# Forming part of the output projection's summed weight blocks with plain sync-queue loads and a VectorE add, and rearranging the tiles that hold them

A Trainium2 kernel in Tile, reviewed for correctness before it was run.

## The reference

~~~python
import jax, jax.numpy as jnp
from jax import lax
import numpy as np
D_MODEL = 1024
BATCH = 1
SEQ = 512
DEPTH = 1
MEM_LEN = 256
MIX_WIDTH = D_MODEL
HGRN_WIDTH = MIX_WIDTH // 2
MLSTM_WIDTH = MIX_WIDTH - HGRN_WIDTH
HGRN_HEADS = 4
HGRN_HEAD_DIM = HGRN_WIDTH // HGRN_HEADS
MLSTM_HEADS = 4
MLSTM_HEAD_DIM = MLSTM_WIDTH // MLSTM_HEADS
CONV_WIDTH = 5
XATTN_HEADS = 4
XATTN_HEAD_DIM = D_MODEL // XATTN_HEADS
D_FF = 4 * D_MODEL
CHUNK = 64
NORM_EPS = 1e-6
MLSTM_FGATE_BIAS = 3.0
IN_SPLITS = (HGRN_WIDTH, HGRN_WIDTH, HGRN_WIDTH, HGRN_WIDTH, HGRN_WIDTH,
             MLSTM_WIDTH, MLSTM_WIDTH, MLSTM_WIDTH, MLSTM_WIDTH,
             MLSTM_HEADS, MLSTM_HEADS, MLSTM_HEADS, MLSTM_HEADS)
D_IN = 5 * HGRN_WIDTH + 4 * MLSTM_WIDTH + 4 * MLSTM_HEADS
kernel_name = "bidir_hgrn2_mlstm_hybrid_encoder"
def rmsnorm(x, g):
    x32 = x.astype(jnp.float32)
    y = x32 * lax.rsqrt(jnp.mean(x32 * x32, axis=-1, keepdims=True) + NORM_EPS)
    return (y * g.astype(jnp.float32)).astype(x.dtype)
def head_rmsnorm(h, g, n_heads):
    b, s, w = h.shape
    h32 = h.astype(jnp.float32).reshape(b, s, n_heads, w // n_heads)
    h32 = h32 * lax.rsqrt(jnp.mean(h32 * h32, axis=-1, keepdims=True) + NORM_EPS)
    return (h32.reshape(b, s, w) * g.astype(jnp.float32)).astype(h.dtype)
def split_cols(t, sizes):
    idx = np.cumsum(np.array(sizes))[:-1].tolist()
    return jnp.split(t, idx, axis=-1)
def to_heads(t, n_heads):
    b, s, w = t.shape
    return t.reshape(b, s, n_heads, w // n_heads).transpose(0, 2, 1, 3)
def from_heads(t):
    b, h, s, d = t.shape
    return t.transpose(0, 2, 1, 3).reshape(b, s, h * d)
def to_chunks(t):
    b, h, s = t.shape[:3]
    t = t.reshape(b, h, s // CHUNK, CHUNK, *t.shape[3:])
    return jnp.moveaxis(t, 2, 0)
def from_chunks(t):
    t = jnp.moveaxis(t, 0, 2)
    b, h, n, c = t.shape[:4]
    return t.reshape(b, h, n * c, *t.shape[4:])
def flip_seq(t):
    return jnp.flip(t, axis=2)
def hgrn2_scan(q, k, v, log_f):
    b, h, _, dk = q.shape
    dv = v.shape[-1]
    tril = jnp.tril(jnp.ones((CHUNK, CHUNK), dtype=bool))
    def step(state, xs):
        qc, kc, vc, lfc = xs
        cum = jnp.cumsum(lfc, axis=-2)
        o_inter = jnp.einsum('bhtd,bhde->bhte', qc * jnp.exp(cum), state)
        diff = cum[:, :, :, None, :] - cum[:, :, None, :, :]
        decay = jnp.exp(jnp.where(tril[:, :, None], diff, -jnp.inf))
        scores = jnp.einsum('bhtd,bhsd,bhtsd->bhts', qc, kc, decay)
        o_intra = jnp.einsum('bhts,bhse->bhte', scores, vc)
        cum_last = cum[:, :, -1:, :]
        k_dec = kc * jnp.exp(cum_last - cum)
        state = (jnp.exp(cum_last[:, :, 0, :])[..., None] * state
                 + jnp.einsum('bhsd,bhse->bhde', k_dec, vc))
        return state, o_inter + o_intra
    s0 = jnp.zeros((b, h, dk, dv), jnp.float32)
    xs = tuple(to_chunks(t.astype(jnp.float32)) for t in (q, k, v, log_f))
    _, o = lax.scan(step, s0, xs)
    return from_chunks(o)
def mlstm_scan(q, k, v, ig, log_fg):
    b, h, _, d = q.shape
    tril = jnp.tril(jnp.ones((CHUNK, CHUNK), dtype=bool))
    def step(carry, xs):
        c_st, n_st, m = carry
        qc, kc, vc, igc, lfc = xs
        cum = jnp.cumsum(lfc, axis=-1)
        log_d = cum[..., :, None] - cum[..., None, :] + igc[..., None, :]
        log_d = jnp.where(tril, log_d, -jnp.inf)
        log_inter = cum + m[..., None]
        m_t = jnp.maximum(jnp.max(log_d, axis=-1), log_inter)
        d_mat = jnp.exp(log_d - m_t[..., None])
        w_inter = jnp.exp(log_inter - m_t)
        scores = jnp.einsum('bhtd,bhsd->bhts', qc, kc) * d_mat
        num = (jnp.einsum('bhts,bhse->bhte', scores, vc)
               + w_inter[..., None] * jnp.einsum('bhtd,bhde->bhte', qc, c_st))
        den = jnp.sum(scores, axis=-1) + w_inter * jnp.einsum('bhtd,bhd->bht', qc, n_st)
        h_out = num / jnp.maximum(jnp.abs(den), jnp.exp(-m_t))[..., None]
        cum_last = cum[..., -1]
        log_w = cum_last[..., None] - cum + igc
        m_new = jnp.maximum(cum_last + m, jnp.max(log_w, axis=-1))
        carry_w = jnp.exp(cum_last + m - m_new)
        k_w = kc * jnp.exp(log_w - m_new[..., None])[..., None]
        c_st = carry_w[..., None, None] * c_st + jnp.einsum('bhsd,bhse->bhde', k_w, vc)
        n_st = carry_w[..., None] * n_st + jnp.sum(k_w, axis=-2)
        return (c_st, n_st, m_new), h_out
    init = (jnp.zeros((b, h, d, d), jnp.float32),
            jnp.zeros((b, h, d), jnp.float32),
            jnp.zeros((b, h), jnp.float32))
    xs = tuple(to_chunks(t.astype(jnp.float32)) for t in (q, k, v, ig, log_fg))
    _, hs = lax.scan(step, init, xs)
    return from_chunks(hs)
def layer_lower_bounds(logits):
    p = jax.nn.softmax(logits.astype(jnp.float32), axis=1)
    c = jnp.cumsum(p, axis=1)
    return c - c[:, :1]
def lower_bounded_log_forget(z, lb):
    z = z.astype(jnp.float32)
    return jnp.logaddexp(jnp.log(lb), jnp.log1p(-lb) + jax.nn.log_sigmoid(z))
def centred_dwconv(x, w, b):
    y = lax.conv_general_dilated(
        x, w[:, None, :], window_strides=(1,),
        padding=[(CONV_WIDTH // 2, CONV_WIDTH // 2)],
        dimension_numbers=('NWC', 'WIO', 'NWC'),
        feature_group_count=x.shape[-1])
    return y + b
def token_mixer(xn, w_in, b_in, lb_fwd, lb_bwd, conv_w, conv_b, hgrn_g, mlstm_g, w_out):
    proj = xn @ w_in + b_in
    (h_q, h_f_fwd, h_f_bwd, h_i, h_g,
     m_q, m_k, m_v, m_o,
     m_ig_fwd, m_ig_bwd, m_fg_fwd, m_fg_bwd) = split_cols(proj, IN_SPLITS)
    q_h = to_heads(jax.nn.silu(h_q), HGRN_HEADS)
    v_h = to_heads(h_i, HGRN_HEADS)
    lf_fwd = to_heads(lower_bounded_log_forget(h_f_fwd, lb_fwd), HGRN_HEADS)
    lf_bwd = to_heads(lower_bounded_log_forget(h_f_bwd, lb_bwd), HGRN_HEADS)
    k_fwd = -jnp.expm1(lf_fwd)
    k_bwd = -jnp.expm1(lf_bwd)
    o_h = (hgrn2_scan(q_h, k_fwd, v_h, lf_fwd)
           + flip_seq(hgrn2_scan(flip_seq(q_h), flip_seq(k_bwd), flip_seq(v_h), flip_seq(lf_bwd))))
    hgrn_out = head_rmsnorm(from_heads(o_h).astype(xn.dtype), hgrn_g, HGRN_HEADS) * jax.nn.silu(h_g)
    qk = jax.nn.silu(centred_dwconv(jnp.concatenate([m_q, m_k], axis=-1), conv_w, conv_b))
    m_q, m_k = jnp.split(qk, 2, axis=-1)
    q_m = to_heads(m_q, MLSTM_HEADS)
    k_m = to_heads(m_k, MLSTM_HEADS) * (MLSTM_HEAD_DIM ** -0.5)
    v_m = to_heads(m_v, MLSTM_HEADS)
    ig_fwd = jnp.swapaxes(m_ig_fwd, 1, 2).astype(jnp.float32)
    ig_bwd = jnp.swapaxes(m_ig_bwd, 1, 2).astype(jnp.float32)
    lfg_fwd = jax.nn.log_sigmoid(jnp.swapaxes(m_fg_fwd, 1, 2).astype(jnp.float32))
    lfg_bwd = jax.nn.log_sigmoid(jnp.swapaxes(m_fg_bwd, 1, 2).astype(jnp.float32))
    h_m = (mlstm_scan(q_m, k_m, v_m, ig_fwd, lfg_fwd)
           + flip_seq(mlstm_scan(flip_seq(q_m), flip_seq(k_m), flip_seq(v_m),
                                 flip_seq(ig_bwd), flip_seq(lfg_bwd))))
    mlstm_out = head_rmsnorm(from_heads(h_m).astype(xn.dtype), mlstm_g, MLSTM_HEADS) * jax.nn.sigmoid(m_o)
    return jnp.concatenate([hgrn_out, mlstm_out], axis=-1) @ w_out
def cross_attention(xn, memn, w_q, w_kv, w_o):
    b, s, _ = xn.shape
    q = (xn @ w_q).reshape(b, s, XATTN_HEADS, XATTN_HEAD_DIM)
    k, v = jnp.split(memn @ w_kv, 2, axis=-1)
    k = k.reshape(b, -1, XATTN_HEADS, XATTN_HEAD_DIM)
    v = v.reshape(b, -1, XATTN_HEADS, XATTN_HEAD_DIM)
    scores = jnp.einsum('bqhd,bkhd->bhqk', q, k).astype(jnp.float32) * (XATTN_HEAD_DIM ** -0.5)
    p = jax.nn.softmax(scores, axis=-1).astype(v.dtype)
    o = jnp.einsum('bhqk,bkhd->bqhd', p, v).reshape(b, s, D_MODEL)
    return o @ w_o
def squared_relu_mlp(xn, w_up, w_down):
    return jnp.square(jax.nn.relu(xn @ w_up)) @ w_down
def setup_inputs(seed: int = 0) -> dict:
    key = jax.random.key(seed)
    ks = jax.random.split(key, 20)
    def nrm(k, shape, scale):
        return jax.random.normal(k, shape, jnp.float32) * scale
    def gain(k, shape):
        return 1.0 + 0.05 * jax.random.normal(k, shape, jnp.float32)
    fgate_offset = jnp.concatenate([jnp.zeros((D_IN - 2 * MLSTM_HEADS,), jnp.float32),
                                    jnp.full((2 * MLSTM_HEADS,), MLSTM_FGATE_BIAS, jnp.float32)])
    return {
        "x": nrm(ks[0], (BATCH, SEQ, D_MODEL), 1.0),
        "mem": nrm(ks[1], (BATCH, MEM_LEN, D_MODEL), 1.0),
        "norm_mix": gain(ks[2], (DEPTH, D_MODEL)),
        "norm_xattn": gain(ks[3], (DEPTH, D_MODEL)),
        "norm_mem": gain(ks[4], (DEPTH, D_MODEL)),
        "norm_mlp": gain(ks[5], (DEPTH, D_MODEL)),
        "norm_final": gain(ks[6], (D_MODEL,)),
        "w_in": nrm(ks[7], (DEPTH, D_MODEL, D_IN), D_MODEL ** -0.5),
        "b_in": nrm(ks[8], (DEPTH, D_IN), 0.02) + fgate_offset,
        "hgrn_lb_logits": nrm(ks[9], (2, DEPTH, HGRN_WIDTH), 0.5),
        "hgrn_norm": gain(ks[10], (DEPTH, HGRN_WIDTH)),
        "mlstm_conv_w": nrm(ks[11], (DEPTH, CONV_WIDTH, 2 * MLSTM_WIDTH), CONV_WIDTH ** -0.5),
        "mlstm_conv_b": nrm(ks[12], (DEPTH, 2 * MLSTM_WIDTH), 0.02),
        "mlstm_norm": gain(ks[13], (DEPTH, MLSTM_WIDTH)),
        "w_out": nrm(ks[14], (DEPTH, MIX_WIDTH, D_MODEL), MIX_WIDTH ** -0.5),
        "w_xq": nrm(ks[15], (DEPTH, D_MODEL, D_MODEL), D_MODEL ** -0.5),
        "w_xkv": nrm(ks[16], (DEPTH, D_MODEL, 2 * D_MODEL), D_MODEL ** -0.5),
        "w_xo": nrm(ks[17], (DEPTH, D_MODEL, D_MODEL), D_MODEL ** -0.5),
        "w_up": nrm(ks[18], (DEPTH, D_MODEL, D_FF), D_MODEL ** -0.5),
        "w_down": nrm(ks[19], (DEPTH, D_FF, D_MODEL), D_FF ** -0.5),
    }
def reference(x, mem, norm_mix, norm_xattn, norm_mem, norm_mlp, norm_final, w_in, b_in,
              hgrn_lb_logits, hgrn_norm, mlstm_conv_w, mlstm_conv_b, mlstm_norm, w_out,
              w_xq, w_xkv, w_xo, w_up, w_down):
    lb = layer_lower_bounds(hgrn_lb_logits)
    for l in range(DEPTH):
        x = x + token_mixer(rmsnorm(x, norm_mix[l]), w_in[l], b_in[l], lb[0, l], lb[1, l],
                            mlstm_conv_w[l], mlstm_conv_b[l], hgrn_norm[l], mlstm_norm[l], w_out[l])
        x = x + cross_attention(rmsnorm(x, norm_xattn[l]), rmsnorm(mem, norm_mem[l]),
                                w_xq[l], w_xkv[l], w_xo[l])
        x = x + squared_relu_mlp(rmsnorm(x, norm_mlp[l]), w_up[l], w_down[l])
    return rmsnorm(x, norm_final)
_drawn_inputs = setup_inputs
def setup_inputs(seed=0):
    import zlib
    import numpy as np
    out = dict(_drawn_inputs(seed))
    spreads = {}
    factors = {'norm_xattn': 8.0,
     'norm_mem': 8.0,
     'hgrn_norm': 2.713,
     'mlstm_conv_b': 8.0,
     'mlstm_norm': 3.136,
     'norm_mlp': 6.197}
    for name, (base, spread) in spreads.items():
        noise = np.random.default_rng([zlib.crc32(name.encode()), seed]).standard_normal(out[name].shape)
        drawn = base * np.exp(spread * noise) if base else spread * noise
        out[name] = __import__('jax').numpy.asarray(drawn.astype(out[name].dtype))
    for name, factor in factors.items():
        out[name] = (out[name] * factor).astype(out[name].dtype)
    return out
~~~

## The kernel before

This version passed the check below.

Parts that the change does not touch are left out, as marked.

~~~python
from contextlib import ExitStack
from itertools import chain
import numpy as np
import concourse.bass as bass
import concourse.tile as tile
from concourse import mybir
from concourse._compat import with_exitstack
F32 = mybir.dt.float32
F32R = mybir.dt.float32r
U8 = mybir.dt.uint8
AF = mybir.ActivationFunctionType
ALU = mybir.AluOpType
AX = mybir.AxisListType
PSUM = bass.MemoryType.PSUM
P = 128
S = 512
D = 1024
M = 256
KT = D // P
NT = S // P
NH = 4
EPS = 1e-6
NEG = -1.0e30
KSCALE = float(128 ** -0.5)
XSCALE = float(256 ** -0.5)
V_XATTN, V_MEM, V_MLP = 0, 8, 16
V_Q, V_FF, V_FB, V_G = 24, 28, 32, 36
V_MQK, V_MO, V_GATE = 40, 48, 52
V_HN, V_MN = 53, 57
V_CW, V_CB, V_LB = 61, 101, 109
NV = 117
C_ID, C_MF, C_MB, C_SEL, NC1 = 0, 128, 256, 384, 392
C_INC, C_SUF, C_ISUF, C_PRE, C_ONE = 0, 128, 256, 384, 512
NC_ = NC1 + 640
LEVELS = (1, 2, 4, 8, 16, 32, 64)
# ... lines 36 to 60 left out
SEQ = _split_order()
SIDX = {key: i for i, key in enumerate(SEQ)}
NSTREAM = len(SEQ) - 12
@with_exitstack
def trunk(ctx: ExitStack, tc: tile.TileContext, x, mem, wpk, vec, cst, lmask, rmask, rows, out):
    nc = tc.nc
    big = ctx.enter_context(tc.tile_pool(name="big", bufs=1))
    sb = ctx.enter_context(tc.tile_pool(name="sb", bufs=1))
    psm = ctx.enter_context(tc.tile_pool(name="psm", bufs=4, space=PSUM))
    pss = ctx.enter_context(tc.tile_pool(name="pss", bufs=4, space=PSUM))
# ... lines 71 to 75 left out
    def T(tag, w, bufs, dt=F32):
        return (sb if w == 516 else big).tile([P, w], dt, tag=tag, name=nm(tag), bufs=bufs)
    def mmb():
        return psm.tile([P, 512], F32, tag="mm", name=nm("mm"))
    def smb():
        return pss.tile([P, 512], F32, tag="sm", name=nm("sm"))
    def tiny(w):
        return sb.tile([P, w], F32, tag=f"tiny{w}", name=nm("tiny"), bufs=2 if w == 8 else 6)
# ... lines 84 to 86 left out
    A16 = lambda: T("as", 2560, 2)
    A4 = lambda dt=F32: T("a4", 1024, 10, dt)
    T2 = lambda: T("t2", 516, 5)
    G4 = lambda dt=F32: T("gate", 1024, 2, dt)
    RG = lambda: T("rg", 1024, 1)
    VV = lambda: T("vv", 516, 8)
    XT = lambda: [T("xT", 4096, 2, F32R) for _ in range(2)]
    YT1 = lambda dt=F32R: T("yT", 1024, 8, dt)
    hl = lambda t: (t[:, 0:512], t[:, 512:1024])
    cs = sb.tile([P, NC1], F32, name="cs")
    vc = sb.tile([P, NV], F32, name="vc")
    NLV = len(LEVELS) - 1
    lm = sb.tile([P, NLV * 64], U8, name="lm")
# ... lines 100 to 104 left out
    misc = sb.tile([P, 64], F32, name="misc")
# ... lines 106 to 113 left out
    def behind(a, b):
        tc.add_manual_dep(a.ins, b.ins.name, mybir.DependencyInfo(mybir.DependencyClass.NoSync, mybir.DependencyReason.DATA),
                          reason="order of an engine")
    def load_x(t):
        nc.sync.dma_start(out=xtile[t], in_=x[t * P:t * P + P, :])
    row_load = nc.scalar.dma_start(out=grow1[96:97, :], in_=rows[0:1, :])
    load_x(0)
# ... lines 121 to 134 left out
    def small_setup():
        lmf = A4()
        nc.sync.dma_start(out=vc, in_=vec)
        nc.sync.dma_start(out=lmf[:, 0:len(LEVELS) * P], in_=lmask)
        for j in range(2):
            a = lmf[64 * j:64 * j + 64, 64 * j:NLV * P]
# ... lines 141 to 153 left out
    selr = sb.tile([P, 8], F32R, name="selr")
# ... lines 155 to 183 left out
    def load(i):
        if i >= NSTREAM or i in st_tiles:
            return
        t = T("st", 1024, 3)
        nc.sync.dma_start(out=t, in_=wpk[i])
        st_tiles[i] = t
    def split(i):
# ... lines 191 to 207 left out
    def mm3(ps, ah, al, bh, bl, first, last):
        pe.matmul(ps, lhsT=ah, rhs=bh, start=first, stop=False)
        pe.matmul(ps, lhsT=ah, rhs=bl, start=False, stop=False)
        pe.matmul(ps, lhsT=al, rhs=bh, start=False, stop=last)
    def xk(tiles, n=512):
        o = []
# ... lines 214 to 218 left out
    def proj_d(mat, c0, xs, n=512, count=2):
        for j in range(count):
# ... lines 221 to 228 left out
            tick()
    def proj_t(mat, k0, c0, xs, ntile=4, pre=None, late=False):
        acc = [mmb() for _ in range(ntile)]
        def part(t, q, w):
# ... lines 233 to 260 left out
    load(3)
    junk, junk0 = xT[1][:, 0:1025], G4()
    rx, tp = {}, {}
    def x_stat(t):
# ... lines 265 to 292 left out
    ET = mybir.EngineType
# ... lines 294 to 341 left out
    def bias_row(i):
        b = T2()
        nc.sync.dma_start(out=b[:, 0:512], in_=rows[1 + i // 2:2 + i // 2, (i % 2) * 512:(i % 2) * 512 + 512].to_broadcast([P, 512]))
        return b
    bvh = bias_row(0)
# ... lines 347 to 353 left out
    ys = [None] * 8
    def hgrn_evac(p, which, psums, st):
        for j, ps in psums:
            h = 2 * p + j
            if which == 0:
# ... lines 359 to 362 left out
                v.scalar_tensor_tensor(out=qt[:, 0:512], in0=ps, scalar=bq, in1=sg[:, 0:512], op0=ALU.add, op1=ALU.mult)
                st[h] = {"q": qt}
            else:
                dr = which - 1
                s_ = st[h]
                if dr == 0:
                    s_["f"], s_["k"] = A4(), A4()
                z = slice(dr * 512, dr * 512 + 512)
                c = dr * 4 + h
# ... lines 372 to 378 left out
    def hgrn_pair(p):
        hs = (2 * p, 2 * p + 1)
        q, f, k = [[hst[h][n] for h in hs] for n in ("q", "f", "k")]
        q2 = [A4(), A4()]
        A = [A16(), A16()]
        D = A[0][:, 2048:2560]
# ... lines 385 to 393 left out
        def scores(ps, rhs):
            for j in range(2):
                for w in range(4):
                    for i in range(2):
# ... lines 398 to 400 left out
                        if ready[1] is not None and j == w == i == 0:
                            for o in ready[1]:
                                tc.add_manual_dep(mm.ins, o.ins.name,
# ... lines 404 to 447 left out
        for j in range(2):
            for dr in range(2):
                ps = smb()
                for i in range(2):
                    if dr == 0:
                        pe.matmul(ps[:, i * 256:i * 256 + 256], lhsT=k[j][:, i * P:i * P + P], rhs=q2[j][:, 768:1024], start=True, stop=True)
                    else:
                        pe.matmul(ps[:, i * 256:i * 256 + 256], lhsT=k[j][:, 768 + i * P:768 + i * P + P], rhs=q2[j][:, 0:256], start=True, stop=True)
                dst = ap(A[j], 256, [512, 2], [1, 256]) if dr == 0 else ap(A[j], 1024, [512, 2], [1, 256])
                sc.activation(dst, ps[:, :].rearrange("p (i t) -> p i t", t=256), AF.Copy)
            yield
        outs = []
# ... lines 460 to 516 left out
    def mix_start():
        for p in range(4):
# ... lines 519 to 523 left out
            split_out(*s3, e[:, 0:256])
            sta_m[p].update(P1=tuple(t[:, 0:256] for t in ys[p]), P7=s3)
    def mix_forms():
        while mixT and formers:
# ... lines 528 to 545 left out
            sta_m[p].update(P2=(yh[:, 0:256], yl[:, 0:256]), P4=(yh[:, 256:512], yl[:, 256:512]))
            for u, nme in ((0, "P5"), (256, "P6")):
                sta_m[p][nme] = (ya[:, u:u + 256], ya[:, 512 + u:768 + u])
    ml = {}
    def gates_proj():
# ... lines 551 to 553 left out
        for k in range(8):
            z = slice(k * P, k * P + P)
            pe.matmul(ps, lhsT=gh[:, z], rhs=xs[k][0], start=k == 0, stop=False)
            pe.matmul(ps, lhsT=gh[:, z], rhs=xs[k][1], start=False, stop=k == 7)
        grow = A4()
        sc.activation(grow[:, 0:512], ps, AF.Identity, bias=vc[:, V_GATE:V_GATE + 1])
        ml["grow"] = grow
    def gates_chain():
# ... lines 562 to 565 left out
        gt = sb.tile([P, 64], F32, name="gt")
# ... lines 567 to 586 left out
        for _ in range(4):
            yield
        tri = A4()
        nc.sync.dma_start(out=tri[:, 0:640], in_=cst[:, NC1:NC_])
        pb = smb()
        for i, c in enumerate((C_INC, C_SUF, C_ISUF, C_PRE, C_ONE)):
            pe.matmul(pb[:, i * 32:i * 32 + 32], lhsT=tri[:, c:c + P], rhs=lf, start=True, stop=True)
        bd = sb.tile([P, 128], F32, name="bd")
# ... lines 595 to 609 left out
        yield
        lp = A4()
        gp.memset(lp[:, 0:512], 0.0)
        for dr in range(2):
# ... lines 614 to 621 left out
        rm = lp[:, 512:1024]
        nc.sync.dma_start(out=rm[0:64, 0:512], in_=rmask)
        yield
        fm = A4()
        Fr, mr = fm[:, 0:512], fm[:, 512:1024]
        gp.memset(Fr[0:64, 0:512], 0.0)
# ... lines 628 to 644 left out
        em = sb.tile([P, 32], F32, name="em")
# ... lines 646 to 648 left out
        ar = big.tile([P, 512], F32R, name="ar")
# ... lines 650 to 737 left out
    def hgrn_proj(p):
        for which, g in enumerate((0, 512, 1024)):
            for j, ps in enumerate(proj_d("in", g + 256 * p, xs)):
                hgrn_evac(p, which, [(j, ps)], hst)
    def gate_proj(c0, bcol, silu, buf=G4):
        gt = buf()
        for j, ps in enumerate(proj_d("in", c0, xs)):
            g = gt[:, j * 512:j * 512 + 512]
            b = vc[:, bcol + j:bcol + j + 1]
            sc.activation(g, ps, AF.Sigmoid, bias=b)
            if silu:
                v.scalar_tensor_tensor(out=g, in0=ps, scalar=b, in1=g, op0=ALU.add, op1=ALU.mult)
        return gt
    def qk_proj(p):
        for isk in range(2):
            for j, ps in enumerate(proj_d("in", 2560 + 512 * isk + 256 * p, xs)):
                conv_evac(2 * p + j, isk, ps)
                yield
    def hgrn_gate(p):
        gt = gate_proj(2048 + 256 * p, V_G + 2 * p, True)
        for j in range(2):
            hst[2 * p + j]["gate"] = gt[:, j * 512:j * 512 + 512]
    def hgrn_start(p):
        chains.append(hgrn_pair(p))
    def mlstm_start(p, gt):
        for j in range(2):
            chains.append(mlstm_chain(2 * p + j, gt[:, j * 512:j * 512 + 512]))
    gates_proj()
    chains.append(gates_chain())
    hgrn_proj(0)
    hgrn_start(0)
    hgrn_gate(0)
    hgrn_proj(1)
    hgrn_gate(1)
    until_scored(0)
    pace[0] = 3
    hgrn_start(1)
    list(qk_proj(0))
    rate[0] = 2
    mv_proj()
    mo0 = gate_proj(4096, V_MO, False, RG)
    rate[0] = 1
    mo1 = gate_proj(4352, V_MO + 2, False)
    mt = [A4(), A4()]
    for t in range(2):
        a = mt[t]
        nc.sync.dma_start(out=a, in_=mem[t * P:t * P + P, :])
        s2_ = tiny(2)
        for c in range(2):
            jk = smb()
            sc.activation(jk, a[:, c * 512:c * 512 + 512], AF.Square, accum_out=s2_[:, c:c + 1])
        ss = tiny(1)
        v.tensor_tensor(out=ss, in0=s2_[:, 0:1], in1=s2_[:, 1:2], op=ALU.add)
        r, _ = rstd_of(ss, 1, D)
        v.tensor_scalar(out=a, in0=a, scalar1=r, scalar2=None, op0=ALU.mult)
    until_scored(1)
    mlstm_start(0, mo0)
    memT = [A4(F32R) for _ in range(4)]
    ms = [(memT[k // 2][:, (k % 2) * 512:(k % 2) * 512 + 256], memT[k // 2][:, (k % 2) * 512 + 256:(k % 2) * 512 + 512])
          for k in range(8)]
    for k in range(8):
        ps = smb()
        for t in range(2):
            pe.transpose(ps[:, t * P:t * P + P], mt[t][:, k * P:k * P + P], ident)
        g = vc[:, V_MEM + k:V_MEM + k + 1]
        hi, lo = ms[k]
        sc.activation(hi, ps[:, 0:256], AF.Copy, scale=g)
        v.scalar_tensor_tensor(out=lo, in0=ps[:, 0:256], scalar=g, in1=hi.bitcast(F32), op0=ALU.mult, op1=ALU.subtract)
    list(qk_proj(1))
    x2T = XT()
    mixT += x2T
    mix_start()
    mix_forms()
    mlstm_start(1, mo1)
    kT = [A4(F32R) for _ in range(4)]
    for i in range(4):
        for j, ps in enumerate(proj_d("kv", 256 * i, ms, 256)):
            split_out(kT[i][:, j * 512:j * 512 + 256], kT[i][:, j * 512 + 256:j * 512 + 512], ps[:, :256])
    mvx = {}
    for c in range(2):
        for t, ps in proj_t("kv", 0, 1024 + 512 * c, ms, 2):
            d = A4(F32R)
            split_out(d[:, 0:512], d[:, 512:1024], ps)
            mvx[t, c] = d
    ORDER = ("P1", "P2", "P6", "P5", "P7", "P3", "P4")
    LATE = [(p, g) for p in ORDER[2:] for g in range(2)]
    JOBS = {f: [("P1", 0), ("P2", 0), ("P1", 1), ("P2", 1)] + LATE for f in range(4)}
    JOBS[-2] = JOBS[-1] = [(p, g) for p in ("P1", "P7", "P2", "P5", "P6", "P3", "P4") for g in range(2)]
    jobs_hl, sums, q_made, waiting = {}, {}, [None], []
    def block(f, g, kh, c):
        return SIDX["t", "down" if f >= 0 else "xo" if f == -1 else "out", max(f, 0) * 8 + 2 * g + 4 * kh, 512 * c]
    def sum_loads(f, names):
        parts = {"T2": ((0, 1), (1, 1), (0, 0)), "U": ((0, 1), (0, 0)), "T3": ((0, 1), (1, 1))}
        for nme in names:
            if nme == "T3":
                t2 = [G4()[:, :] for _ in range(2)]
            else:
                t = A16()
                t2 = [t[:, g * 1024:g * 1024 + 1024] for g in range(2)]
            for g in range(2):
                sums[f, nme, g] = t2[g]
        return [add_block(sums[f, nme, g], block(f, g, *parts[nme][i]), i > 0)
                for i in range(3) for nme in names for g in range(2) if i < len(parts[nme])]
    def add_block(dst, idx, accumulate=True):
        kw = dict(accum_op=ALU.add) if accumulate else {}
        return gp.dma_start(out=dst, in_=wpk[idx], **kw)
    PLAIN = {"P1": (0, 0), "P2": (1, 0), "P3": (1, 1)}
    SUMS = {f: {"P6": "T2", "P5": "U", "P7": "T3", "P4": "T2"} for f in range(4)}
    SUMS[-2] = SUMS[-1] = {"P6": "T3", "P5": "U", "P7": "T3", "P4": "T3"}
    def job(f, n):
        if n >= len(JOBS[f]):
            if f == -2:
                split(SIDX["d", "xq", 0, 0] + n - len(JOBS[f]))
            elif f < 3:
                split(SIDX["d", "up", 0, 1024 * (f + 1)] + n - len(JOBS[f]))
            return None
        p, g = JOBS[f][n]
        if p in PLAIN:
            i = block(f, g, *PLAIN[p])
            split(i)
            return hl_tiles[i]
        if (f, n) not in jobs_hl:
            s_ = sums[f, SUMS[f][p], g]
            hi, lo = T("wh", 1024, 3, F32R), T("wl", 1024, 3, F32R)
            made = split_out(hi, lo, s_)
            if f == -1 and n == 2:
                for a, b in zip(made, q_made[0]):
                    behind(a, b)
            jobs_hl[f, n] = (hi, lo)
            if f < 0 and p == "P7":
                later = lambda: add_block(s_, block(f, g, 0, 0))
                if f == -2:
                    waiting.append(later)
                else:
                    later()
            if p == "P6":
                add_block(s_, block(f, g, 1, 0))
        return jobs_hl[f, n]
    INTO = {"P1": [(0, 0, 1)], "P2": [(0, 0, 1)], "P5": [(2, 1, 1)], "P6": [(0, 1, -1)], "P3": [(0, 1, 1)], "P7": [(2, 1, -1)],
            "P4": [(2, 0, 1)]}
    INTO = {f: INTO for f in range(4)}
    INTO[-2] = INTO[-1] = {**INTO[0], "P6": [(2, 1, -1), (0, 1, -1)], "P7": [(2, 1, -1), (2, 0, 1)]}
    LAST = {f: {("P2", 0, 0), ("P3", 0, 1), ("P4", 2, 0), ("P7" if f >= 0 else "P6", 2, 1)} for f in JOBS}
    def by_blocks(f, sta, banks, done, ready=None, after=None):
        user = {"P1": 0, "P2": 1, "P5": 2, "P6": 0, "P3": 2, "P7": 0 if f >= 0 else 3, "P4": 0}
        opens = {"P1", "P2", "P5"} if f >= 0 else {"P1", "P2", "P5", "P7"}
        held = {}
        def product(p, g, u, w, first, end):
            for k in range(2):
                ah, al = [t[:, u * P:u * P + P] for t in sta[2 * g + k][p]]
                bh, bl = [t[:, k * 512:k * 512 + 512] for t in w]
                new = first and k == 0 and p in opens
                fl = dict(skip_group_check=True)
                ps = held[user[p]][u]
                pe.matmul(ps, lhsT=ah, rhs=bh, start=new, stop=False, **fl)
                pe.matmul(ps, lhsT=ah, rhs=bl, start=False, stop=False, **fl)
                pe.matmul(ps, lhsT=al, rhs=bh, start=False, stop=end and k == 1, **fl)
            if after is not None:
                after()
        def ahead(n):
            with tc.high_priority():
                for m in range(n, n + 3):
                    job(f, m)
                i = max(hl_tiles)
                for m in range(i + 1, i + 4):
                    load(m)
            if n == 8 and 0 <= f < 3:
                sum_loads(f + 1, ("U", "T3"))
            return job(f, n)
        def finished(p, u):
            for t0, c, sign in INTO[f][p]:
                done(t0 + u, c, held[user[p]][u], sign, (p, t0, c) in LAST[f])
        n = 0
        while n < len(JOBS[f]):
            p, g = JOBS[f][n]
            if ready is not None:
                ready(p, g)
            if user[p] not in held:
                held[user[p]] = banks[user[p]]()
            if p == "P4":
                ws = [ahead(n), ahead(n + 1)]
                for u in range(2):
                    for g in range(2):
                        product(p, g, u, ws[g], False, g == 1)
                    finished(p, u)
                n += 2
                continue
            w = ahead(n)
            for u in range(2):
                product(p, g, u, w, g == 0, g == 1)
                if g == 1:
                    finished(p, u)
            n += 1
    sm2, mm2 = (lambda: [smb(), smb()]), (lambda: [mmb(), mmb()])
    xr = {}
    def load_xr(c):
        for t in range(4):
            xr[t, c] = VV()[:, 0:512]
            nc.sync.dma_start(out=xr[t, c], in_=x[t * P:t * P + P, c * 512:c * 512 + 512])
    load_xr(0)
    sum_loads(-2, ("T3",))
    def stats(ssum, t, c):
        junk = T2()
        return sc.activation(junk[:, 0:512], xr[t, c], AF.Square, accum_out=ssum[:, 2 * t + c:2 * t + c + 1])
    def rstd_tok(st, n=1.0):
        s4 = tiny(4)
        v.tensor_tensor(out=s4[:, :].unsqueeze(2), in0=ap(st, 0, [2, 4], [1, 1]), in1=ap(st, 1, [2, 4], [1, 1]), op=ALU.add)
        ms_ = tiny(4)
        v.tensor_scalar(out=ms_, in0=s4, scalar1=1.0 / D, scalar2=EPS, op0=ALU.mult, op1=ALU.add)
        return ms_
    st1 = misc[:, 26:34]
    last_add = [None]
    def residual(st, dst, gcol, waits):
        whole = []
        def add(t, c, ps, sign, last):
            z = xr[t, c]
            last_add[0] = v.tensor_tensor(out=z, in0=z, in1=ps, op=ALU.add if sign > 0 else ALU.subtract)
            if last:
                stats(st, t, c)
                if t % 2:
                    whole.append([waits[t - 1, c], t - 1, c])
        def turn_two(t, c):
            for k0 in (0, 2):
                ps = smb()
                for k in range(2):
                    for u in range(2):
                        pe.transpose(ps[:, k * 256 + u * P:k * 256 + u * P + P], xr[t + u, c][:, (k0 + k) * P:(k0 + k) * P + P], ident)
                for k in range(2):
                    kk, z = k0 + k, ps[:, k * 256:k * 256 + 256]
                    g = vc[:, gcol + 4 * c + kk:gcol + 4 * c + kk + 1]
                    hi = dst[c][:, kk * 1024 + t * P:kk * 1024 + t * P + 256]
                    lo = dst[c][:, kk * 1024 + 512 + t * P:kk * 1024 + 512 + t * P + 256]
                    sc.activation(hi, z, AF.Copy, scale=g)
                    v.scalar_tensor_tensor(out=lo, in0=z, scalar=g, in1=hi.bitcast(F32), op0=ALU.mult, op1=ALU.subtract)
        def after():
            for w in list(whole):
                w[0] -= 1
                if w[0] < 0:
                    whole.remove(w)
                    turn_two(w[1], w[2])
        def last_pair():
            turn_two(*whole.pop(0)[1:])
            assert not whole
        return add, after, last_pair
    def first_two(key, xs_, last_pair):
        i0 = SIDX[key]
        for j in range(2):
            split(i0 + j)
        w = [hl_tiles[i0 + j] for j in range(2)]
        for j in range(2, 5):
            load(i0 + j)
        two = [mmb(), mmb()]
        for half in (4, 0):
            for j in range(2):
                for k in range(half, half + 4):
                    z = slice(k * P, k * P + P)
                    mm3(two[j], w[j][0][:, z], w[j][1][:, z], xs_[k][0], xs_[k][1], k == 4, k == 3)
                    if j == 0 and k == 7:
                        last_pair()
                        with tc.high_priority():
                            behind(split(i0 + 2), last_add[0])
        return two
    add_1, after_1, last_1 = residual(st1, x2T, V_XATTN, {(0, 0): 14, (2, 1): 2, (0, 1): 1, (2, 0): 0})
    parts, fixed = [0], ExitStack()
    def mix_ready(p, g):
        if (p, g) == ("P1", 1):
            for g_ in range(2):
                sums[-2, "U", g_] = A4()[:, :]
                nc.sync.dma_start(out=sums[-2, "U", g_], in_=wpk[block(-2, g_, 0, 1)])
        if (p, g) == ("P7", 1):
            while len(valued) < 4:
                tick1()
            load_xr(1)
        if (p, g) == ("P2", 0):
            drain()
            for g_ in range(2):
                add_block(sums[-2, "U", g_], block(-2, g_, 0, 0))
            while waiting:
                waiting.pop(0)()
            fixed.enter_context(tc.manual_schedule(engines={mybir.EngineType.PE}))
    def mix_after():
        parts[0] += 1
        if parts[0] % 2 == 0:
            tick()
        after_1()
    by_blocks(-2, sta_m, (mm2, mm2, sm2, sm2), add_1, mix_ready, mix_after)
    x2 = xk(x2T)
    ms1 = rstd_tok(st1)
    esc = misc[:, 50:58]
    gp.tensor_tensor(out=esc[:, 0:4], in0=ms1, in1=nh.to_broadcast([P, 4]), op=ALU.pow)
    v.tensor_scalar(out=esc[:, 0:4], in0=esc[:, 0:4], scalar1=XSCALE, scalar2=None, op0=ALU.mult)
    v.tensor_scalar(out=esc[:, 4:8], in0=esc[:, 0:4], scalar1=-1.0, scalar2=None, op0=ALU.mult)
    os_ = [None] * 8
    qd = {}
    def xattn_chain(h):
        sp = [smb(), smb()]
        for t in range(4):
            ps = sp[t // 2][:, (t % 2) * 256:(t % 2) * 256 + 256]
            for j in range(2):
                qh, ql = qd[h][j][:, t * P:t * P + P], qd[h][j][:, 512 + t * P:512 + t * P + P]
                kh, kl = kT[h][:, j * 512:j * 512 + 256], kT[h][:, j * 512 + 256:j * 512 + 512]
                mm3(ps, qh, ql, kh, kl, j == 0, j == 1)
        mx, sm, rs = tiny(4), tiny(4), tiny(4)
        prs = []
        for u in range(2):
            v.tensor_reduce(out=mx[:, 2 * u:2 * u + 2], in_=sp[u][:, :].rearrange("p (t k) -> p t k", k=256), op=ALU.max, axis=AX.X)
            v.tensor_tensor(out=mx[:, 2 * u:2 * u + 2], in0=mx[:, 2 * u:2 * u + 2], in1=esc[:, 4 + 2 * u:6 + 2 * u], op=ALU.mult)
            pr = T2()
            for i in range(2):
                t = 2 * u + i
                sc.activation(pr[:, i * 256:i * 256 + 256], sp[u][:, i * 256:i * 256 + 256], AF.Exp, bias=mx[:, t:t + 1],
                              scale=esc[:, t:t + 1], accum_out=sm[:, t:t + 1])
            v.reciprocal(rs[:, 2 * u:2 * u + 2], sm[:, 2 * u:2 * u + 2])
            for i in range(2):
                z = pr[:, i * 256:i * 256 + 256]
                v.tensor_scalar(out=z, in0=z, scalar1=rs[:, 2 * u + i:2 * u + i + 1], scalar2=None, op0=ALU.mult)
            prs.append(pr)
        yield
        pp = [smb(), smb()]
        for t in range(4):
            for j in range(2):
                c = (t % 2) * 256 + j * P
                pe.transpose(pp[j][:, t * P:t * P + P], prs[t // 2][:, c:c + P], ident)
        pT = T("as", 2560, 2, F32R)
        for j in range(2):
            split_out(pT[:, j * 1024:j * 1024 + 512], pT[:, j * 1024 + 512:j * 1024 + 1024], pp[j])
        yield
        for j in range(2):
            ps = mmb() if h < 2 else smb()
            for kt in range(2):
                vt = mvx[kt, h // 2]
                e0 = (h % 2) * 256 + j * P
                mm3(ps, vt[:, e0:e0 + P], vt[:, 512 + e0:512 + e0 + P], pT[:, kt * 1024:kt * 1024 + 512],
                    pT[:, kt * 1024 + 512:kt * 1024 + 1024], kt == 0, kt == 1)
            d = YT1()
            split_out(d[:, 0:512], d[:, 512:1024], ps)
            os_[2 * h + j] = hl(d)
            if j == 0:
                one[h] = A4(F32R)
            y1, z1 = one[h][:, j * 512:j * 512 + 256], one[h][:, j * 512 + 256:j * 512 + 512]
            sa = T2()[:, 0:512]
            if h < 2:
                if j == 0:
                    of[h] = A4()
                o = of[h][:, j * 512:j * 512 + 512]
                sc.activation(o, ps, AF.Copy)
                v.tensor_tensor(out=sa[:, 0:256], in0=o[:, 0:256], in1=o[:, 256:512], op=ALU.subtract)
                split_out(y1, z1, sa[:, 0:256])
                sta_o[2 * h + j]["P7"] = (y1, z1)
                continue
            p = 2 * (h - 2) + j
            e = sta_o[p]
            x1, x2_ = [of[h - 2][:, j * 512 + u:j * 512 + u + 256] for u in (0, 256)]
            ya = A4(F32R)[:, :] if h == 2 else x3T[1][:, j * 1024:j * 1024 + 1024]
            s4 = T2()[:, 0:256]
            v.tensor_tensor(out=sa[:, 0:256], in0=x2_, in1=ps[:, 256:512], op=ALU.subtract)
            v.tensor_tensor(out=sa[:, 256:512], in0=sa[:, 0:256], in1=x1, op=ALU.subtract)
            v.tensor_tensor(out=s4, in0=ps[:, 0:256], in1=sa[:, 256:512], op=ALU.add)
            split_out(ya[:, 0:512], ya[:, 512:1024], sa)
            split_out(y1, z1, s4)
            e["P5"], e["P6"] = [(ya[:, u:u + 256], ya[:, 512 + u:768 + u]) for u in (0, 256)]
            e["P3"] = (y1, z1)
            for u, nme in enumerate(("P2", "P4")):
                e[nme] = (d[:, u * 256:u * 256 + 256], d[:, 512 + u * 256:768 + u * 256])
    of, one = {}, {}
    sta_o = [{} for _ in range(4)]
    first_xq = first_two(("d", "xq", 0, 0), x2, last_1)
    fixed.close()
    for h in range(4):
        if h > 1:
            sum_loads(-1, (("T3",), ("U",))[h - 2])
        qd[h] = []
        for ps in first_xq if h == 0 else proj_d("xq", 256 * h, x2):
            d = YT1()
            q_made[0] = split_out(d[:, 0:512], d[:, 512:1024], ps)
            qd[h].append(d)
        chains.append(xattn_chain(h))
    st2 = misc[:, 34:42]
    x3T = XT()
    def heads_in(p, g):
        if (p, g) in (("P1", 1), ("P7", 1), ("P2", 0)):
            tick()
        while p == "P2" and len(sta_o[2 * g + 1]) < 7:
            tick()
        if (p, g) == ("P5", 0):
            drain()
    add_2, after_2, last_2 = residual(st2, x3T, V_MLP, {(0, 0): 4, (2, 1): 2, (0, 1): 1, (2, 0): 0})
    for p in range(4):
        sta_o[p]["P1"] = tuple(t[:, 0:256] for t in os_[p])
    ctx.enter_context(tc.manual_schedule(engines={mybir.EngineType.PE}))
    by_blocks(-1, sta_o, (mm2, mm2, sm2, sm2), add_2, heads_in, after_2)
    drain()
    x3 = xk(x3T)
    ms2 = rstd_tok(st2)
    r4 = tiny(4)
    r4_made = gp.tensor_tensor(out=r4, in0=ms2, in1=nh.to_broadcast([P, 4]), op=ALU.pow)
    rrow = RG()
    def rms_row():
        ps = smb()
        for t in range(4):
            pe.transpose(ps[:, t * P:t * P + P], r4[:, t:t + 1].to_broadcast([P, P]), ident)
        sc.activation(rrow[:, 0:512], ps, AF.Copy)
    def finish(t, r, first):
        o = 1 - first
        ends[t] = [None, sc.activation(xr[t, first], xr[t, first], AF.Copy, scale=r)]
        (nc.scalar if t == 3 else nc.sync).dma_start(out=out[t * P:t * P + P, first * 512:first * 512 + 512], in_=xr[t, first])
        z = xr[t, o]
        ends[t][0] = v.scalar_tensor_tensor(out=z, in0=z, scalar=r, in1=gfin[:, o * 512:o * 512 + 512], op0=ALU.mult, op1=ALU.mult)
        nc.sync.dma_start(out=out[t * P:t * P + P, o * 512:o * 512 + 512], in_=z)
    st3 = misc[:, 42:50]
    pieces, half, ends, s_last = {}, {}, {}, [None]
    def add_to(t, c, ps, sign, fin=False):
        z = xr[t, c]
        added = v.tensor_tensor(out=z, in0=z, in1=ps, op=ALU.add if sign > 0 else ALU.subtract)
        if not fin:
            return
        squared = stats(st3, t, c)
        if t == 3 and t in pieces:
            behind(s_last[0], added)
            behind(ends[2][1], squared)
        if t not in pieces:
            pieces[t] = c
            half[t] = tiny(1)
            v.tensor_scalar(out=half[t], in0=st3[:, 2 * t + c:2 * t + c + 1], scalar1=1.0 / D, scalar2=EPS, op0=ALU.mult, op1=ALU.add)
            v.tensor_tensor(out=z, in0=z, in1=gfin[:, c * 512:c * 512 + 512], op=ALU.mult)
            return
        s1, r = tiny(1), tiny(1)
        s_last[0] = v.tensor_scalar(out=s1, in0=st3[:, 2 * t + c:2 * t + c + 1], scalar1=1.0 / D, scalar2=half[t], op0=ALU.mult, op1=ALU.add)
        if t == 3:
            behind(ends[2][0], s_last[0])
        gp.tensor_tensor(out=r, in0=s1, in1=nh, op=ALU.pow)
        finish(t, r, pieces[t])
    for f in range(4):
        sta = []
        o = sum_loads(f, ("T2", "U", "T3") if f == 0 else ("T2",))
        if f == 0:
            for a in o:
                behind(a, r4_made)
        for p in range(4):
            a = []
            two = None
            if f == p == 0:
                two = first_two(("d", "up", 0, 0), x3, last_2)
                rms_row()
            for j in range(2):
                if two:
                    ps = two[j]
                else:
                    ps, = proj_d("up", 1024 * f + P * (p + 4 * j), x3, count=1)
                y = T2()[:, 0:512]
                v.scalar_tensor_tensor(out=y, in0=ps, scalar=0.0, in1=rrow[:, 0:512], op0=ALU.max, op1=ALU.mult)
                sc.activation(y, y, AF.Square)
                a.append(y)
            if p % 2 == 0:
                a11 = A4(F32R)
            o = (p % 2) * 512
            e = {}
            h, l = a11[:, o:o + 256], a11[:, o + 256:o + 512]
            split_out(h, l, a[0][:, 0:256])
            e["P1"] = (h, l)
            kb = A4(F32R)
            split_out(kb[:, 0:512], kb[:, 512:1024], a[1])
            e["P2"], e["P4"] = [(kb[:, u:u + 256], kb[:, 512 + u:768 + u]) for u in (0, 256)]
            sa, sb_ = T2()[:, 0:512], T2()[:, 0:512]
            s1, s2, s3, s4 = sa[:, 0:256], sa[:, 256:512], sb_[:, 0:256], sb_[:, 256:512]
            x1, x2_, x3_, x4 = a[0][:, 0:256], a[0][:, 256:512], a[1][:, 0:256], a[1][:, 256:512]
            v.tensor_tensor(out=s1, in0=x2_, in1=x4, op=ALU.subtract)
            v.tensor_tensor(out=s2, in0=s1, in1=x1, op=ALU.subtract)
            v.tensor_tensor(out=s3, in0=x1, in1=x2_, op=ALU.subtract)
            v.tensor_tensor(out=s4, in0=x3_, in1=s2, op=ALU.add)
            ya, yb = YT1(), YT1()
            split_out(ya[:, 0:512], ya[:, 512:1024], sa)
# ... lines 1210 to 1214 left out
        if fin:
            gfin = RG()
            nc.sync.dma_start(out=gfin, in_=rows[3:4, :].to_broadcast([P, D]))
        by_blocks(f, sta, (sm2, mm2, sm2), lambda t, c, ps, sign, last: add_to(t, c, ps, sign, fin and last))
def _consts():
# ... lines 1220 to 1239 left out
def kernel(**inputs):
# ... lines 1241 to 1253 left out
    mats["gate"] = wg
    wpk = np.empty((len(SEQ), P, 1024), f32)
    for i, (kind, m, k0, c0) in enumerate(SEQ):
        W = mats[m]
        if kind == "d":
            wpk[i] = W[:, c0:c0 + P].reshape(8, P, P).transpose(1, 0, 2).reshape(P, 1024)
        else:
            wpk[i] = W[k0 * P:k0 * P + 256, c0:c0 + 512].reshape(2, P, 512).transpose(1, 0, 2).reshape(P, 1024)
    vec = np.zeros((P, NV), f32)
    def put(c, a):
# ... lines 1264 to 1286 left out
    rows[3] = g["norm_final"]
    nc = _bacc.Bacc("TRN2", target_bir_lowering=False, num_devices=1)
    arrays, args = {}, []
    for name, a in (("x", x), ("mem", mem), ("wpk", wpk), ("vec", vec), ("cst", cst),
# ... lines 1291 to 1293 left out
        args.append(nc.dram_tensor(f"in_{name}", a.shape, mybir.dt.from_np(a.dtype), kind="ExternalInput").ap())
    o = nc.dram_tensor("out_0", (S, D), F32, kind="ExternalOutput").ap()
# ... lines 1296 to 1300 left out
~~~

## The change

The output projection multiplies by sums of weight blocks, and both groups' sums were built by accumulating DMAs on the GpSimd queue. The change keeps that route for group 0. Group 1's "T3" and "U" sums are built by a helper, `quick_sum`, which loads the two blocks through the sync queue into a result tile and a staging tile and adds them on VectorE. Group 1's "T3" moves to an `a4` tile so that it need not wait for the gate tiles, and group 1's "U" takes the gate slot that becomes free after the chains are drained.

~~~diff
--- before.py
+++ after.py
@@ -934,9 +934,11 @@
         for t in range(4):
             xr[t, c] = VV()[:, 0:512]
             nc.sync.dma_start(out=xr[t, c], in_=x[t * P:t * P + P, c * 512:c * 512 + 512])
     load_xr(0)
-    sum_loads(-2, ("T3",))
+    sums[-2, "T3", 0] = G4()[:, :]
+    add_block(sums[-2, "T3", 0], block(-2, 0, 0, 1), False)
+    add_block(sums[-2, "T3", 0], block(-2, 0, 1, 1))
     def stats(ssum, t, c):
         junk = T2()
         return sc.activation(junk[:, 0:512], xr[t, c], AF.Square, accum_out=ssum[:, 2 * t + c:2 * t + c + 1])
     def rstd_tok(st, n=1.0):
@@ -998,21 +1000,27 @@
                             behind(split(i0 + 2), last_add[0])
         return two
     add_1, after_1, last_1 = residual(st1, x2T, V_XATTN, {(0, 0): 14, (2, 1): 2, (0, 1): 1, (2, 0): 0})
     parts, fixed = [0], ExitStack()
+    def quick_sum(nme, g, t, b0, b1):
+        other = T("st", 1024, 3)
+        for dst, b in ((t, b0), (other, b1)):
+            nc.sync.dma_start(out=dst, in_=wpk[block(-2, g, *b)])
+        v.tensor_tensor(out=t, in0=t, in1=other, op=ALU.add)
+        sums[-2, nme, g] = t[:, :]
     def mix_ready(p, g):
-        if (p, g) == ("P1", 1):
-            for g_ in range(2):
-                sums[-2, "U", g_] = A4()[:, :]
-                nc.sync.dma_start(out=sums[-2, "U", g_], in_=wpk[block(-2, g_, 0, 1)])
+        if (p, g) == ("P1", 0):
+            quick_sum("T3", 1, A4(), (0, 1), (1, 1))
+            sums[-2, "U", 0] = A4()[:, :]
+            nc.sync.dma_start(out=sums[-2, "U", 0], in_=wpk[block(-2, 0, 0, 1)])
         if (p, g) == ("P7", 1):
             while len(valued) < 4:
                 tick1()
             load_xr(1)
         if (p, g) == ("P2", 0):
             drain()
-            for g_ in range(2):
-                add_block(sums[-2, "U", g_], block(-2, g_, 0, 0))
+            add_block(sums[-2, "U", 0], block(-2, 0, 0, 0))
+            quick_sum("U", 1, G4(), (0, 1), (0, 0))
             while waiting:
                 waiting.pop(0)()
             fixed.enter_context(tc.manual_schedule(engines={mybir.EngineType.PE}))
     def mix_after():
~~~

## The check

The check is the build for the chip, then a run in the instruction-level simulator with its race detector on. The run must end, and the outputs must be finite and agree with the reference within bounds. The ways it can end:

A. it passes
B. a data race: two accesses to the same memory (SBUF, PSUM or DRAM) that nothing orders, a PSUM bank conflict among them
C. a semaphore race: a wait that different increments can meet, or an increment or clear that is not ordered with a wait and can change what the wait sees
D. deadlock or hang: instructions wait on each other for ever, whether the build finds the cycle, the simulator stops, or the run times out
E. NaN or inf turns up in an output or on the way
F. wrong values: finite, but they differ from the reference by more than the check allows
G. a read of memory that was never written or still holds another tile's data, or an access out of bounds
H. the build refuses the kernel: no space, an operand or instruction that the hardware rules do not allow, or a check of the builder such as low-precision accumulation
I. the chip stops the program with an error

## The review, before the run

**Job order.** `JOBS[-2]` runs P1 (0,1), P7 (2,3), P2 (4,5), P5 (6,7), P6 (8,9), P3 (10,11), P4 (12,13). `ahead(n)` makes jobs n to n+2, then loads the three stream blocks after `max(hl_tiles)`. Every sum exists in Python before use:
- T3/0 is set before `by_blocks`, and job 2 reads it.
- T3/1 is set at ready (P1,0), and `ahead(1)` reads it as job 3.
- U/0 and U/1 are set by ready (P2,0), and `ahead(4)` and `ahead(5)` read them.

**Values.** T3 is (0,1)+(1,1) and U is (0,1)+(0,0), as in `parts`. The fp32 VectorE add replaces a two-term DMA accumulate. The `waiting` list still adds (0,0) to both T3 tiles after P7. Safe.

**Ordering of accesses.** All tiles come from pools, so Tile orders the DMA, the add, `split_out` and the later accumulate. No PSUM bank is touched. Both VectorE inputs start at partition 0. Shapes are [128,1024] throughout.

**`gate`, 2 slots.** T3/0 takes one. U/1 takes the other, requested after `drain()` has emitted every reader of `mo1`. The two tiles of `sum_loads(-1, ("T3",))` come after P5/1 and P4/0 have been emitted. Safe.

**`a4`, 10 slots.** `kT` and `mvx` hold 8. Two more are taken, as before, now T3/1 and U/0. T3/1 lives until P4, but `one` and `of` are requested only after `by_blocks(-2)`. The request moves from ready (P1,1) to ready (P1,0), one `tick()` earlier. That is a small risk if a chain requests an `a4` tile in that tick.

**`st`, 3 slots, first use.** `other = T("st", 1024, 3)` now shares the ring of the stream loads. At (P1,0) the ring may hold P1/0, P1/1 and P2/0. `other` then waits for the split of P1/0, which is job 0. Job 0 does not depend on T3/1, so the slot comes free. Safe.

**`st`, second use.** This place deserves the least trust. `ahead(3)` runs jobs 3, 4 and 5, so `max(hl_tiles)` becomes P2/1. The loop `for m in range(i + 1, i + 4): load(m)` has then requested P3/0, P3/1 and the first xq block. `NSTREAM = len(SEQ) - 12` fits this reading: the 12 blocks outside the stream are the two (0,1) blocks of each of the six products.

All three `st` slots therefore belong to those loads before ready (P2,0) runs `quick_sum("U", 1, G4(), (0, 1), (0, 0))`. Its `other` is the fourth tile and needs one of them released. They are released by these splits:
- P3/0: job 10, emitted in `ahead(8)`.
- P3/1: job 11.
- xq block 0: job 14.

Job 7 (P5/1) must first split U/1 into a `wh`/`wl` pair, 3 slots each. Tiles of one tag are first written in code order, so job 10's `wh` cannot be written before job 7's. Job 7 needs the VectorE add, the add needs `other`, `other` needs an `st` slot, and that slot needs job 10. This is a closed cycle.

High priority does not open it, because none of these instructions is ready. Ignoring the tag order does not readily help either. Jobs 8, 9 and 10 would then fill the three `wh` slots, while PE, under `manual_schedule`, must run P5/1's product first.

The earlier version had no such edge. Its U sums were loaded straight into `a4` and accumulated by GpSimd DMA, using no `st` slot.

The remaining doubt is the body of `split`, which is not shown. If it wrote tags other than `wh`/`wl`, job 10 could run early and free the slot. `job` returns `hl_tiles[i]` and its own `wh`/`wl` pairs interchangeably, which suggests one ring.

Chances: A 14%, B 2%, C 1%, D 77%, E 0.5%, F 2%, G 1%, H 2%, I 0.5%.

Forecast: D

## The result

The version deadlocked.

~~~text
DeadlockException: Deadlock detected!
Tile st_570_3480 (needed by I-3482, InstDMACopy from kernel.py::1007) is waiting for a slot of tag 'st' of pool 'big' (bufs=3); all of that tag's slots are held by st_546_3356, st_561_3434, st_568_3460.
Tile gate_653_3994 (needed by I-3996, InstDMACopy from kernel.py::843) is waiting for a slot of tag 'gate' of pool 'big' (bufs=2); all of that tag's slots are held by gate_537_3338, gate_569_3479.
If the tiles on a line above must be live at the same time, raise bufs= for their tag or give some of them another tag.
  line 1304, in kernel: with tile.TileContext(nc) as tc:
~~~

## The repair

A later version passed the same check. Against the failing version:

~~~diff
--- before.py
+++ after.py
@@ -996,31 +996,31 @@
                     mm3(two[j], w[j][0][:, z], w[j][1][:, z], xs_[k][0], xs_[k][1], k == 4, k == 3)
                     if j == 0 and k == 7:
                         last_pair()
                         with tc.high_priority():
                             behind(split(i0 + 2), last_add[0])
         return two
     add_1, after_1, last_1 = residual(st1, x2T, V_XATTN, {(0, 0): 14, (2, 1): 2, (0, 1): 1, (2, 0): 0})
     parts, fixed = [0], ExitStack()
     def quick_sum(nme, g, t, b0, b1):
-        other = T("st", 1024, 3)
+        other = A16()[:, 0:1024]
         for dst, b in ((t, b0), (other, b1)):
             nc.sync.dma_start(out=dst, in_=wpk[block(-2, g, *b)])
         v.tensor_tensor(out=t, in0=t, in1=other, op=ALU.add)
         sums[-2, nme, g] = t[:, :]
     def mix_ready(p, g):
         if (p, g) == ("P1", 0):
+            while len(valued) < 4:
+                tick1()
             quick_sum("T3", 1, A4(), (0, 1), (1, 1))
             sums[-2, "U", 0] = A4()[:, :]
             nc.sync.dma_start(out=sums[-2, "U", 0], in_=wpk[block(-2, 0, 0, 1)])
         if (p, g) == ("P7", 1):
-            while len(valued) < 4:
-                tick1()
             load_xr(1)
         if (p, g) == ("P2", 0):
             drain()
             add_block(sums[-2, "U", 0], block(-2, 0, 0, 0))
             quick_sum("U", 1, G4(), (0, 1), (0, 0))
             while waiting:
                 waiting.pop(0)()
             fixed.enter_context(tc.manual_schedule(engines={mybir.EngineType.PE}))
     def mix_after():
~~~

## Which parts matter

Each of these was run through the same check:

- only the part of the repair at lines 1005 to 1005 (from `other = T("st", 1024, 3)`) of the failing version: passed the check
- only the part of the repair at lines 1012 to 1012 (from `quick_sum("T3", 1, A4(), (0, 1), (1, 1))`) of the failing version: deadlocked, as before
- only the part of the repair at lines 1016 to 1017 (from `while len(valued) < 4:`) of the failing version: deadlocked, as before

## Why

**The fault.** The line is `other = T("st", 1024, 3)` in `quick_sum`, reached from `quick_sum("U", 1, G4(), (0, 1), (0, 0))`. It puts a fourth tile into the three-slot ring that `load` uses for streamed weight blocks. At that point in the code, all three slots belong to blocks whose readers come later.

**Which call stalled.** Both `quick_sum` calls share line 1007, but the tile numbers separate them. `st_570_3480` directly follows `gate_569_3479`. Only the "U" call evaluates `G4()` just before requesting `other`; the "T3" call passes `A4()`.

**Code order.** The holders `st_546_3356`, `st_561_3434` and `st_568_3460` all have lower numbers, so they were created before the waiter. The calls to `ahead` account for three such tiles, assuming the stream order the review used:
- `ahead(0)` calls `split` up to P1/1, and its `load` loop reaches P3/0.
- `ahead(2)` splits P2/0, and the loop reaches P3/1.
- `ahead(3)` splits P2/1, and the loop reaches the first xq block.

Only then does `mix_ready` run for ("P2", 0) and request `other`. P3/0 is split as job 10, first emitted in `ahead(8)`; P3/1 is job 11; the xq block is job 14. All three come after the waiter.

**The cycle.**
1. `other` waits for a slot, and the first to come free would be P3/0's, after job 10.
2. Job 7 (P5/1) precedes job 10 and reads `sums[-2, "U", 1]`, so it needs the VectorE add, which needs `other`.
3. Job 7 takes a `wh`/`wl` pair from rings of three. If `split` uses the same rings, job 10's pair is the fourth counted from job 7's. It must be first written after job 7's, and it needs a slot that job 7's product gives back.

On that reading job 10 cannot run, and no `st` slot comes free.

**The second line of the message is a consequence.** Counting back from `load_xr`, line 843 is the return of `add_block`. The next gate tiles are those of `sum_loads(-1, ("T3",))`. By its place in the code, `gate_537_3338` is group 0's T3, held until P4. `gate_569_3479` is the U tile whose sum never completes. Neither can be released while that sum is stalled.

**The repair.** Changing line 1005 to `other = A16()[:, 0:1024]` takes the staging tile from tag `as`. The helper then uses no `st` slot, and the edge from the sum to the stream ring is gone. Alone, it passed. This is a cure, because a dependency is removed and no check is loosened.

Adding the `while len(valued) < 4:` loop at ("P1", 0) and removing it at ("P7", 1) each left the deadlock when tried alone. The passing run of line 1005 shows that neither is needed for this check. What they contribute is not settled.

**Not settled.** The body of `split` and the stream order are left out, so the three holders' blocks and the `wh`/`wl` edge are inferred. Whether the "T3" call alone could keep its `st` tile is not run. Raising `bufs` for `st` is not run either, and the room for it is not shown.

## On a chip

The build stops while slots are being assigned, so no program from this version reaches a chip. The cycle is real, since sum, product and slot release wait on one another, and a program emitted with those waits could be expected to hang; that is inferred from the code and the tool message, and nothing was run on a chip.

## The review in hindsight

The review was right, in both the letter and the place. The deciding step was counting the prefetch in `ahead` against the ring size: "All three `st` slots therefore belong to those loads before ready (P2,0) runs". It then followed each holder to the job that splits it (10, 11 and 14) and saw that job 7 precedes them all and needs the staging tile.

It kept the two calls of the helper apart. It called the first safe, because the slot comes from job 0, which does not need the sum. The message names the second call's tile, though no run tests the first on its own.

It also treated `split` as the open link, because the body is left out, and kept 14% for a pass on that account. The runs do not show that body, so the doubt was fair. The gate line in the message does not contradict its "Safe" for `gate`, because those slots cannot be released while the sum is stalled.

## What to carry to other kernels

When a helper borrows a scratch tile from a ring that a prefetcher fills, count how many slots the prefetcher already owns at that point in code order and find the line that frees each. If every freeing line comes after a consumer of the helper's result and cannot run ahead of it, the ring closes into a deadlock, even though the scratch tile itself is short-lived. Check each call site separately, since the ring's contents can differ between them. When the tool lists several waits, use tile numbers and line numbers to tell the root from waits that only queue behind it.
